# A change to a kernel

A Trainium2 kernel in Tile. Each change is traced through the code before it is run; then its result is given, and at the end why.

## The inputs

From the reference program:

~~~python
D_MODEL = 1024
BATCH = 1
SEQ = 1024
DEPTH = 1
MEM_LEN = 256
HEAD_DIM = 128
ATTN_HEADS = 6
ATTN_KV_HEADS = 2
ATTN_GROUP = ATTN_HEADS // ATTN_KV_HEADS
WINDOW = 128
BLOCK = 128
ROPE_DIM = HEAD_DIM // 4
ROPE_THETA = 500000.0
LRU_WIDTH = 768
LRU_BLOCKS = 6
LRU_BLOCK_W = LRU_WIDTH // LRU_BLOCKS
CONV_WIDTH = 4
CONV_LEFT = CONV_WIDTH // 2
LRU_C = 8.0
MEM_HEADS = 4
N_BRANCH = 3
PEER_HEADS = 8
PEER_KEYS = 128
PEER_EXPERTS = PEER_KEYS * PEER_KEYS
PEER_QDIM = 256
PEER_HALF = PEER_QDIM // 2
PEER_TOPK = 16
PEER_CHUNK = 128
EPS = 1e-6
NEG_INF = -1e30
ATTN_Q_W = ATTN_HEADS * HEAD_DIM
ATTN_KV_W = ATTN_KV_HEADS * HEAD_DIM
MEM_Q_W = MEM_HEADS * HEAD_DIM
GATE_W = N_BRANCH * D_MODEL
IN_W = ATTN_Q_W + 2 * ATTN_KV_W + 2 * LRU_WIDTH + MEM_Q_W + GATE_W
kernel_name = "hybrid_swa_rglru_mem_peer_encoder"
~~~

The reference program's inputs, by name, type and shape:

~~~text
x: float32 [1, 1024, 1024]
mem: float32 [1, 256, 1024]
positions: int32 [1, 1024]
g_mix: float32 [1, 1024]
g_mem: float32 [1, 1024]
w_in: float32 [1, 1024, 6400]
gate_b: float32 [1, 3072]
attn_sink: float32 [1, 6]
conv_w: float32 [1, 4, 768]
conv_b: float32 [1, 768]
lru_wr: float32 [1, 2, 6, 128, 128]
lru_br: float32 [1, 2, 768]
lru_wi: float32 [1, 2, 6, 128, 128]
lru_bi: float32 [1, 2, 768]
lru_lambda: float32 [1, 2, 768]
w_mem_kv: float32 [1, 1024, 1024]
p_attn: float32 [1, 768, 1024]
p_lru: float32 [1, 768, 1024]
p_mem: float32 [1, 512, 1024]
w_out: float32 [1, 1024, 1024]
g_ffn: float32 [1, 1024]
w_peer_q: float32 [1, 1024, 2048]
peer_sub_keys: float32 [1, 8, 2, 128, 128]
peer_u: float32 [1, 16384, 1024]
peer_v: float32 [1, 16384, 1024]
g_final: float32 [1024]
~~~

## The kernel

This version passes the check below. Parts that the changes do not touch are left out, as marked.

~~~python
from contextlib import ExitStack
import numpy as np
import concourse.bass as bass
import concourse.tile as tile
from concourse import mybir
from concourse._compat import with_exitstack
F32 = mybir.dt.float32
F32R = mybir.dt.float32r
BF = mybir.dt.bfloat16
I32 = mybir.dt.int32
U32 = mybir.dt.uint32
AF = mybir.ActivationFunctionType
OP = mybir.AluOpType
AX = mybir.AxisListType
PSUM = bass.MemoryType.PSUM
DRAM = bass.MemoryType.DRAM
T = 1024
D = 1024
DC = D // 128
NT = T // 128
M = 256
HD = 128
SCALE = HD ** -0.5
NEG = -1e30
EPS = 1e-6
NE = 16384
GROUPS = ["ddd", "gdd", "gg"]
BUDS = [((0.0,0.0,0.0),0), ((7.0,5.0,3.0),0), ((8.0,5.0,3.0),1)]
EARLY = 0
FIN = (2, 1)
PTV = (1,)
PTM = (1,)
GEND = 127
OJ = 2
UBE = 4
AOI = 1
GDC = 3.0
HSIDE = ("right", "left", "left")
LROWS = 4
HP = 3000
PB = (3, 2, 3)
PBA = (2, 3, 3)
PBM = (3, 1, 4)
RH = 2
BIG = 1.5 * 2.0 ** 23
RC = 0.5
RBUD = 2.0
WB = {"w_raw": 2, "w_hi": 3, "w_lo": 3}
WQ = {"w_raw": 1, "w_hi": 3, "w_lo": 3}
NHELD = 4
WAITG = 20.0
NS = 2
GS = 1
LO_E, LO_A, LO_B, LO_U, LO_V = "V", "PV", "P", "V", "V"
INP, DIR = False, False
UB = 6
RB = 2
VB = 6
SB = 2
GQ = 4
TG = 32
CQ, CK, CV, CX, CL, CM, CG = 0, 6, 8, 10, 16, 22, 26
BOUND = []
LENS = []
# ... lines 65 to 70 left out
NCAND = _p
@with_exitstack
def encoder_layer(ctx, tc, x, mem, pos, g_mix, g_mem, w_in, gate_b, sink, conv_w, conv_b, lru_wr, lru_br,
# ... lines 74 to 76 left out
    tiles = "".join(GROUPS)
    assert len(tiles) == NT
    ND = tiles.count("d")
    mkes = ExitStack()
    consts = mkes.enter_context(tc.tile_pool(name="consts", bufs=1, side="left"))
    small = ctx.enter_context(tc.tile_pool(name="small", bufs=4, side="right"))
    pes = ExitStack()
    pmm = ptr = pss = None
    def psum_banks(*bufs):
        nonlocal pmm, ptr, pss
        pes.close()
        pmm, ptr, pss = [pes.enter_context(tc.tile_pool(name=name, bufs=n, space=PSUM, reuse_waits="tile"))
                         for name, n in zip(("pmm", "ptr", "pss"), bufs)]
    psum_banks(*PB)
    dram = ctx.enter_context(tc.tile_pool(name="dram", bufs=1, space=DRAM))
    dense_tiles = [t for t in range(NT) if tiles[t] == "d"]
    br_d = dram.tile([16, 128, T], F32, name="br_d")
    xn_d = dram.tile([NT, 128, D], F32, name="xn_d")
    h2_d = dram.tile([NT, 128, D], F32, name="h2_d")
    ht_d = dram.tile([2, 128, DC, T], F32, name="ht_d")
    wl_d = dram.tile([6 * DC + DC + 16, 128, DC, 128], F32, name="wl_d")
    NTG = ND * 128 // TG
    if ND:
        g_d = dram.tile([NTG, 128, 128, TG], F32, name="g_d")
    gs_d = [dram.tile([128, 128, 128], F32, name=f"gs_d{k}") for k in range(NS)]
    def const(name, shape, src, dt=F32, eng=None):
        t = consts.tile(shape, dt, name=name)
        (eng or nc.sync).dma_start(t, src)
        return t
    jp = consts.tile([128, 128], I32, name="jp")
    nc.gpsimd.iota(jp, pattern=[[1, 128]], base=0, channel_multiplier=-1)
    ident = consts.tile([128, 128], F32, name="ident")
    nc.vector.tensor_scalar(ident, jp, 0.0, None, op0=OP.is_equal)
    iota_f = consts.tile([128, 128], F32, name="iota_f")
    nc.gpsimd.iota(iota_f, pattern=[[1, 128]], base=0, channel_multiplier=0, allow_small_or_imprecise_dtypes=True)
    tok_f = consts.tile([128, 1], F32, name="tok_f")
# ... lines 113 to 116 left out
    rx = consts.tile([128, NT], F32, name="rx")
    def rsqrt(v, n, pool, y=None):
        if y is None:
            y = pool.tile([128, n], F32, name="rs_y")
        t = pool.tile([128, n], F32, name="rs_t")
        nc.vector.tensor_scalar(y.bitcast(I32), v.bitcast(I32), -0.5, 1597463007.0, op0=OP.mult, op1=OP.add)
        for _ in range(3):
            nc.vector.tensor_mul(t, y, y)
            nc.vector.scalar_tensor_tensor(t, t, -0.5, v, op0=OP.mult, op1=OP.mult)
            nc.vector.scalar_tensor_tensor(y, t, 1.5, y, op0=OP.add, op1=OP.mult)
        return y
    def rms(xts, junks, pool=None, to=None):
        pool = pool or small
        n = len(xts)
        v = pool.tile([128, n], F32, name="vv")
        for k in range(n):
            nc.scalar.activation(junks[k], xts[k], AF.Square, accum_out=v[:, k:k + 1])
        nc.vector.tensor_scalar(v, v, 1.0 / D, EPS, op0=OP.mult, op1=OP.add)
        return rsqrt(v, n, pool, to)
    def mm3(ps, terms, first=True, last=True):
        n = len(terms)
        for k, (lh, ll, rh, rl) in enumerate(terms):
            s = first and k == 0
            e = last and k == n - 1
            nc.tensor.matmul(ps, lh, rh, start=s, stop=False)
            nc.tensor.matmul(ps, lh, rl, start=False, stop=False)
            nc.tensor.matmul(ps, ll, rh, start=False, stop=e)
    turn = {}
    wpools = []
    def split(hi, lo, raw, engines):
        nc.scalar.activation(hi, raw, AF.Copy)
        k = turn[engines] = turn.get(engines, -1) + 1
        eng = nc.gpsimd if engines[k % len(engines)] == "P" else nc.vector
        eng.tensor_sub(lo, raw, hi)
    def ring(name, shape, dt):
        k = turn[name] = (turn.get(name, -1) + 1) % sum(n[name] for _, n in wpools)
        for pool, n in wpools:
            if k < n[name]:
                return pool.tile(shape, dt, name=name, bufs=n[name])
            k -= n[name]
    def load_w(src, engines, nc_=DC, key=None, again=False):
        his, los = [], []
        for hi, lo, n in load_halves(src, engines, nc_, key, again):
            his += [hi[:, c] for c in range(n)]
            los += [lo[:, c] for c in range(n)]
        return his, los
# ... lines 163 to 179 left out
    def load_w256(wide, src0, src1, engines):
        hi = wide.tile([128, DC, 256], F32R, name="wv_hi", bufs=1)
        lo = wide.tile([128, DC, 256], F32R, name="wv_lo", bufs=1)
        for k, src in enumerate((src0, src1)):
            raw = ring("w_raw", [128, DC, 128], F32)
            nc.sync.dma_start(raw, src)
            split(hi[:, :, k * 128:(k + 1) * 128], lo[:, :, k * 128:(k + 1) * 128], raw, engines)
        return hi, lo
    def transposed(xs, gcol, hi, lo):
        n = len(xs)
        for dc in range(DC):
            p = ptr.tile([128, n, 128], F32, name="tr")
            for k in range(n):
                nc.tensor.transpose(p[:, k], xs[k][:, dc * 128:(dc + 1) * 128], ident)
            pv = p.rearrange("p a b -> p (a b)")
            nc.scalar.activation(hi[:, dc], pv, AF.Copy, scale=gcol[:, dc:dc + 1])
            nc.vector.scalar_tensor_tensor(lo[:, dc], pv, gcol[:, dc:dc + 1], hi[:, dc], op0=OP.mult,
                                           op1=OP.subtract)
    def normed(pool, srcs, to=None, have=None):
        n = len(srcs)
        xt = [pool.tile([128, D], F32, name="xin", bufs=n) for _ in srcs]
        xs = [pool.tile([128, D], F32, name="xs", bufs=n) for _ in srcs]
        for k in range(n):
            nc.sync.dma_start(xt[k], srcs[k])
        r = have if have is not None else rms(xt, xs, to=to)
        for k in range(n):
            nc.vector.tensor_scalar(xs[k], xt[k], r[:, k:k + 1], None, op0=OP.mult)
        return xs
    wp = mkes.enter_context(tc.tile_pool(name="wp", bufs=2, side="left"))
    wpools[:] = [(wp, WB)]
    with ExitStack() as pa:
        ahs = ExitStack()
        ah = ahs.enter_context(tc.tile_pool(name="ah", bufs=1, side="right", reuse_waits="tile"))
        h_hi = ah.tile([128, DC, T], F32R, name="h_hi")
        h_lo = ah.tile([128, DC, T], F32R, name="h_lo")
        def proj(src, evac, wide=2):
            hi, lo = load_w(src, LO_E)
            for nh in range(2):
                ps = pmm.tile([128, 512], F32, name="mm")
                sl = slice(nh * 512, (nh + 1) * 512)
                mm3(ps, [(hi[dc], lo[dc], h_hi[:, dc, sl], h_lo[:, dc, sl]) for dc in range(DC)])
                evac(ps, sl)
        mk = pa.enter_context(tc.tile_pool(name="memkv", bufs=1, side="left", reuse_waits="tile"))
        km = mk.tile([128, 4, M], F32, name="km")
        vm = mk.tile([128, 2, 512], F32, name="vm")
        with tc.tile_pool(name="memx", bufs=1, side="left", reuse_waits="tile") as mp, \
                tc.tile_pool(name="xa", bufs=1, side="left", reuse_waits="tile") as xa:
            m_hi = mp.tile([128, DC, M], F32R, name="m_hi")
            m_lo = mp.tile([128, DC, M], F32R, name="m_lo")
            def tokens(half):
                xs = normed(xa, [x[(half * 4 + k) * 128:(half * 4 + k + 1) * 128] for k in range(4)],
                            to=rx[:, half * 4:half * 4 + 4])
                hs_ = slice(half * 512, (half + 1) * 512)
                transposed(xs, gmix, h_hi[:, :, hs_], h_lo[:, :, hs_])
                nc.sync.dma_start(ht_d[0, :, :, hs_], h_hi[:, :, hs_].bitcast(F32))
                nc.sync.dma_start(ht_d[1, :, :, hs_], h_lo[:, :, hs_].bitcast(F32))
            def mem_k(h):
                hi, lo = load_w(w_mem[h], LO_E)
                ps = pmm.tile([128, M], F32, name="mm")
                mm3(ps, [(hi[dc], lo[dc], m_hi[:, dc], m_lo[:, dc]) for dc in range(DC)])
                nc.scalar.activation(km[:, h], ps, AF.Copy)
            def mem_v(q):
                hi, lo = load_w256(mp, w_mem[4 + 2 * q], w_mem[5 + 2 * q], LO_E)
                for mb in range(2):
                    ps = pmm.tile([128, 256], F32, name="mm")
                    sl = slice(mb * 128, (mb + 1) * 128)
                    mm3(ps, [(m_hi[:, dc, sl], m_lo[:, dc, sl], hi[:, dc], lo[:, dc]) for dc in range(DC)])
                    nc.scalar.activation(vm[:, mb, q * 256:(q + 1) * 256], ps, AF.Copy)
            xs = normed(mp, [mem[k * 128:(k + 1) * 128] for k in range(2)])
            transposed(xs, gmem, m_hi, m_lo)
            tokens(0)
# ... lines 251 to 255 left out
        aq = pa.enter_context(tc.tile_pool(name="aq", bufs=1, side="left", reuse_waits="tile"))
        qT = aq.tile([128, 8, T], F32, name="qT")
        vt = aq.tile([128, NT, 256], F32, name="vt")
        with tc.tile_pool(name="lru", bufs=1, side="left", reuse_waits="tile") as lp, \
                tc.tile_pool(name="lruc", bufs=1, side="left", reuse_waits="tile") as lc:
            wr = lc.tile([128, 2, 6, 128], F32, name="wr")
            nc.sync.dma_start(wr, lru_wr)
            wi = lc.tile([128, 2, 6, 128], F32, name="wi")
            nc.sync.dma_start(wi, lru_wi)
            cw = lc.tile([128, 6, 4], F32, name="cw")
            nc.sync.dma_start(cw, conv_w)
            cb = lc.tile([128, 6], F32, name="cb")
            nc.sync.dma_start(cb, conv_b)
            rb = lc.tile([128, 3, 12], F32, name="rb")
# ... lines 270 to 272 left out
            hb = lc.tile([128, 2, 12], F32, name="hb")
            nc.vector.tensor_scalar(hb, rb[:, 0:2], 0.5, None, op0=OP.mult)
            sp = lc.tile([128, 6, 12], F32, name="sp")
# ... lines 276 to 291 left out
            def conv(b):
                xp = lp.tile([128, T + 3], F32, name="xp")
                nc.gpsimd.memset(xp[:, 0:2], 0.0)
                nc.gpsimd.memset(xp[:, T + 2:T + 3], 0.0)
                proj(w_in[CX + b], lambda ps, sl: nc.scalar.activation(xp[:, sl.start + 2:sl.stop + 2], ps, AF.Copy))
                xc = lp.tile([128, T], F32, name="xc", bufs=2)
                nc.scalar.activation(xc, xp[:, 0:T], AF.Identity, scale=cw[:, b, 0:1], bias=cb[:, b:b + 1])
                for j in range(1, 4):
                    nc.vector.scalar_tensor_tensor(xc, xp[:, j:j + T], cw[:, b, j:j + 1], xc, op0=OP.mult, op1=OP.add)
                return xc
            def gelu_gate(b):
                gl = lp.tile([128, T], F32, name="gl", bufs=2)
                proj(w_in[CL + b], lambda ps, sl: nc.scalar.activation(gl[:, sl], ps, AF.Gelu_apprx_tanh))
                return gl
            def recur(b, xc, gl):
                hs = []
                dirs = []
                for d in range(2):
                    c = d * 6 + b
                    tr = lp.tile([128, T], F32, name="l_r", bufs=2)
                    ti = lp.tile([128, T], F32, name="l_i", bufs=2)
                    for wt, dst, k in ((wr, tr, 0), (wi, ti, 1)):
                        for nh in range(2):
                            ps = pss.tile([128, 512], F32, name="ss")
                            sl = slice(nh * 512, (nh + 1) * 512)
                            nc.tensor.matmul(ps, wt[:, d, b], xc[:, sl], start=True, stop=True)
                            nc.scalar.activation(dst[:, sl], ps, AF.Tanh, scale=0.5, bias=hb[:, k, c:c + 1])
                    th = lp.tile([128, T], F32, name="l_t", bufs=2)
                    nc.scalar.activation(th, tr, AF.Tanh, scale=sp2[:, c:c + 1], bias=sp2[:, c:c + 1])
                    nc.scalar.activation(tr, tr, AF.Exp, scale=sp4n[:, c:c + 1], bias=sp4n[:, c:c + 1])
                    dirs.append((tr, ti, th))
                for d in range(2):
                    tr, ti, th = dirs[d]
                    aa = lp.tile([128, T], F32, name="l_a", bufs=2)
                    nc.vector.tensor_scalar(tr, tr, 0.5, 0.5, op0=OP.mult, op1=OP.add)
                    nc.vector.scalar_tensor_tensor(aa, th, 1.0, tr, op0=OP.add, op1=OP.mult)
                    nc.scalar.activation(th, th, AF.Sqrt)
                    nc.vector.scalar_tensor_tensor(tr, aa, 2.0, tr, op0=OP.subtract, op1=OP.mult)
                    nc.vector.tensor_scalar(aa, tr, -2.0, -1.0, op0=OP.mult, op1=OP.add)
                    nc.vector.scalar_tensor_tensor(ti, ti, 1.0, xc, op0=OP.add, op1=OP.mult)
                    nc.vector.tensor_mul(th, th, tr)
                    nc.vector.tensor_mul(ti, ti, th)
                    if d == 0:
                        nc.vector.tensor_tensor_scan(tr, aa, ti, 0.0, op0=OP.mult, op1=OP.add)
                    else:
                        nc.vector.tensor_tensor_scan(tr[:, ::-1], aa[:, ::-1], ti[:, ::-1], 0.0, op0=OP.mult, op1=OP.add)
                    hs.append(tr)
                nc.vector.tensor_add(hs[0], hs[0], hs[1])
                nc.vector.scalar_tensor_tensor(gl, hs[0], -1.0, gl, op0=OP.mult, op1=OP.mult)
                nc.sync.dma_start(br_d[6 + b], gl)
            xc = conv(0)
            for b in range(6):
                gl = gelu_gate(b)
                after = conv(b + 1) if b < 5 else None
                recur(b, xc, gl)
                xc = after
        with tc.tile_pool(name="rope", bufs=1, side="left", reuse_waits="tile") as rp:
            zero = rp.tile([128, 512], F32, name="zero")
            nc.vector.memset(zero, 0.0)
            for k in range(NS):
                for q in range(8):
                    nc.gpsimd.dma_start(gs_d[k][:, q * 16:q * 16 + 16, :].rearrange("j (a b) t -> j a (b t)", a=4),
                                        zero[:, None, :].to_broadcast([128, 4, 512]))
            pi = rp.tile([32, T], I32, name="pi")
            nc.sync.dma_start(pi, pos.to_broadcast([32, T]))
            cosT = rp.tile([32, T], F32, name="cosT")
            sinT = rp.tile([32, T], F32, name="sinT")
            ang = rp.tile([32, T], F32, name="ang")
            fr = rp.tile([32, 2], F32, name="fr")
            nc.sync.dma_start(fr[:, 0:1], inv_freq)
            nc.sync.dma_start(fr[:, 1:2], sgn)
            nc.vector.tensor_copy(ang, pi)
            nc.vector.tensor_scalar(ang, ang, fr[:, 0:1], None, op0=OP.mult)
            n1 = rp.tile([32, T], F32, name="n1")
            n2 = rp.tile([32, T], F32, name="n2")
            nc.vector.tensor_scalar(n1, ang, float(np.float32(1 / (2 * np.pi))), None, op0=OP.mult)
            big = 1.5 * 2.0 ** 23
            nc.vector.tensor_scalar(n1, n1, big, None, op0=OP.add)
            nc.vector.tensor_scalar(n1, n1, -big, None, op0=OP.add)
            nc.vector.tensor_scalar(n2, n1, big * 4096, None, op0=OP.add)
            nc.vector.tensor_scalar(n2, n2, -big * 4096, None, op0=OP.add)
            nc.vector.tensor_sub(n1, n1, n2)
            rest = 2 * np.pi
            for k in range(3):
                if k < 2:
# ... lines 377 to 380 left out
                rest -= cpart
                for nn in (n2, n1):
                    nc.vector.scalar_tensor_tensor(ang, nn, -cpart, ang, op0=OP.mult, op1=OP.add)
            pif = float(np.float32(3.1415925))
            nc.vector.tensor_scalar(ang, ang, pif, -pif, op0=OP.min, op1=OP.max)
            nc.scalar.activation(sinT, ang, AF.Sin)
            nc.vector.tensor_scalar(sinT, sinT, fr[:, 1:2], None, op0=OP.mult)
            nc.scalar.activation(ang, ang, AF.Abs)
            nc.vector.tensor_scalar(ang, ang, -1.0, float(np.float32(np.pi / 2)), op0=OP.mult, op1=OP.add)
            nc.scalar.activation(cosT, ang, AF.Sin)
            for h in (6, 7, 0, 1, 2, 3, 4, 5):
                def ev(ps, sl, h=h):
                    nc.scalar.activation(qT[:, h, sl], ps, AF.Copy)
                proj(w_in[CQ + h], ev)
                rot = rp.tile([32, T], F32, name="rot", bufs=2)
                nc.sync.dma_start(rot[0:16], qT[16:32, h])
                nc.sync.dma_start(rot[16:32], qT[0:16, h])
                nc.vector.tensor_mul(rot, rot, sinT)
                nc.vector.tensor_mul(qT[0:32, h], qT[0:32, h], cosT)
                nc.vector.tensor_add(qT[0:32, h], qT[0:32, h], rot)
            hi, lo = load_w256(rp, w_in[CV], w_in[CV + 1], LO_E)
            for t in range(NT):
                ps = pmm.tile([128, 256], F32, name="mm")
                sl = slice(t * 128, (t + 1) * 128)
                mm3(ps, [(h_hi[:, dc, sl], h_lo[:, dc, sl], hi[:, dc], lo[:, dc]) for dc in range(DC)])
                nc.scalar.activation(vt[:, t], ps, AF.Copy)
        mp = pa.enter_context(tc.tile_pool(name="mema", bufs=1, side="left", reuse_waits="tile"))
        qm = mp.tile([128, 4, T], F32, name="qm")
        for h in range(4):
            proj(w_in[CM + h], lambda ps, sl, h=h: nc.scalar.activation(qm[:, h, sl], ps, AF.Copy))
        ahs.close()
        keep = ctx.enter_context(tc.tile_pool(name="keep", bufs=1, side="right", reuse_waits="tile"))
        psum_banks(*PBA)
        gbv = keep.tile([128, 24], F32, name="gbv")
        nc.sync.dma_start(gbv, gate_b)
        nc.vector.tensor_scalar(gbv, gbv, 0.5, None, op0=OP.mult)
        bnd = keep.tile([128, 2, 256], BF, name="bnd")
        lens = keep.tile([128, 8, 15], F32, name="lens")
        nc.sync.dma_start(lens.rearrange("p a b -> p (a b)"), len_row.to_broadcast([128, 120]))
        def memory_block(n):
            qs = slice(n * 128, (n + 1) * 128)
            sm = mp.tile([128, 4, M], F32, name="sm", bufs=2)
            st = small.tile([128, 3, 4], F32, name="stm")
            for hh in range(2):
                ps = pss.tile([128, 2, M], F32, name="ss")
                for k in range(2):
                    nc.tensor.matmul(ps[:, k], qm[:, 2 * hh + k, qs], km[:, 2 * hh + k], start=True, stop=True)
                nc.vector.tensor_reduce(out=st[:, 0, 2 * hh:2 * hh + 2], in_=ps, axis=AX.X, op=OP.max)
                nc.vector.tensor_scalar(st[:, 0, 2 * hh:2 * hh + 2], st[:, 0, 2 * hh:2 * hh + 2], -SCALE, None, op0=OP.mult)
# ... lines 430 to 436 left out
            po = pmm.tile([128, 4, 128], F32, name="mm")
            pts = []
            for mb in range(2):
                p = ptr.tile([128, 4, 128], F32, name="tr")
                for h in range(4):
                    nc.tensor.transpose(p[:, h], sm[:, h, mb * 128:(mb + 1) * 128], ident)
                pt = mp.tile([128, 4, 128], F32, name="ptm", bufs=4)
                if mb in PTM:
                    nc.vector.tensor_copy(pt, p)
                else:
                    nc.scalar.activation(pt, p, AF.Copy)
                pts.append(pt)
            for h in range(4):
# ... lines 450 to 452 left out
            ob = mp.tile([128, 4, 128], F32, name="obm", bufs=2)
            nc.vector.tensor_copy(ob, po)
            nc.sync.dma_start(br_d[12:16, :, qs].rearrange("c p t -> p c t"), ob)
        with tc.tile_pool(name="att", bufs=2, side="left", reuse_waits="tile") as ap:
            maskb = ap.tile([128, 384], F32, name="maskb", bufs=1)
# ... lines 458 to 460 left out
            snk = ap.tile([128, 6], F32, name="snk", bufs=1)
            nc.sync.dma_start(snk, sink.to_broadcast([128, 6]))
            bndf = ap.tile([128, 512], F32, name="bndf", bufs=1)
            nc.sync.dma_start(bndf, bounds.to_broadcast([128, 512]))
            nc.vector.tensor_copy(bnd.rearrange("p a b -> p (a b)"), bndf)
            for n in range(NT):
                b0, b1 = max(0, n - 1), min(NT, n + 2)
                W = (b1 - b0) * 128
                off = (b0 - (n - 1)) * 128
                qs = slice(n * 128, (n + 1) * 128)
                for kv in range(2):
                    sp_ = ap.tile([128, 3, 384], F32, name="sp_", bufs=3)
                    for g in range(3):
                        ps = pss.tile([128, 384], F32, name="ss")
# ... lines 475 to 477 left out
                    st = small.tile([128, 5, 3], F32, name="st")
# ... lines 479 to 491 left out
                    po = pmm.tile([128, 384], F32, name="mm")
                    for s in range(b1 - b0):
                        p = ptr.tile([128, 3, 128], F32, name="tr")
                        for g in range(3):
                            nc.tensor.transpose(p[:, g], sp_[:, g, s * 128:(s + 1) * 128], ident)
                        pt = ap.tile([128, 384], F32, name="pt", bufs=3)
# ... lines 498 to 503 left out
                    ob = ap.tile([128, 3, 128], F32, name="ob")
# ... lines 505 to 508 left out
    mk = mkes.enter_context(tc.tile_pool(name="mk", bufs=1, side="left", reuse_waits="tile"))
    rt = ctx.enter_context(tc.tile_pool(name="rt", bufs=1, side="right", reuse_waits="tile"))
# ... lines 511 to 513 left out
    def pump(budget, rows=0):
        credits[0] += budget
        while credits[0] > 0 and background:
            cost = next(background[0], None)
            if cost is None:
                background.pop(0)
            else:
                credits[0] -= cost
        if not background:
            credits[0] = 0.0
        gathers.run(min(rows, EARLY - gathers.done))
    def top_keys(rt, v1, ix, sc):
        s2 = rt.tile([128, 128], F32, name="s2", bufs=2)
        nc.vector.max(out=v1[:, 0:8], in_=sc)
        nc.vector.max_index(ix[:, 0:8], v1[:, 0:8], sc)
        nc.vector.match_replace(out=s2, in_to_replace=v1[:, 0:8], in_values=sc, imm_value=-3e38)
        nc.vector.max(out=v1[:, 8:16], in_=s2)
        nc.vector.max_index(ix[:, 8:16], v1[:, 8:16], s2)
    def routing(rt, t, v1, ix):
        ixf = rt.tile([128, 8, 2, 16], BF, name="ixf")
# ... lines 534 to 536 left out
        cand = rt.tile([128, 8, NCAND], F32, name="cand")
# ... lines 538 to 545 left out
        bv = rt.tile([128, 8, 16], F32, name="bv")
        bp = rt.tile([128, 8, 16], U32, name="bp")
        for h in range(8):
            c2 = rt.tile([128, NCAND], F32, name="c2", bufs=2)
# ... lines 550 to 559 left out
        bpf = rt.tile([128, 8, 16], BF, name="bpf")
# ... lines 561 to 563 left out
        sel = (mk if own else rt).tile([128, 2, 128], F32, name=f"sel{t}" if own else "sel")
        gate = (keep if tiles[t] == "g" else mk).tile([128, 128], F32, name=f"gate{t}")
# ... lines 566 to 568 left out
        pk = rt.tile([128, 8, 15], F32, name="pk")
# ... lines 570 to 575 left out
        st = rt.tile([128, 8, 16], F32, name="stt")
        stb = rt.tile([128, 8, 16], BF, name="stb")
        for h0 in range(0, 8, RH):
            hs = slice(h0, h0 + RH)
            ge = rt.tile([128, RH, 16, 16], BF, name="ge")[:, :, 0:15]
# ... lines 581 to 584 left out
            gx = rt.tile([128, RH, 16, 16], F32, name="gx")[:, :, 0:15]
# ... lines 586 to 602 left out
        for h0 in range(0, 8, RH):
            hs = slice(h0, h0 + RH)
            ge = rt.tile([128, RH, 16, 16], BF, name="ge")
# ... lines 606 to 613 left out
        sm = rt.tile([128, 2, 8], F32, name="gsm")
# ... lines 615 to 620 left out
        if tiles[t] == "g":
            idx = keep.tile([128, 128], I32, name=f"idx{t}")
# ... lines 623 to 625 left out
        elif dense_tiles.index(t) < NS:
            idx = mk.tile([128, 128], I32, name=f"idx{t}")
# ... lines 628 to 634 left out
    def after(ins, other):
        tc.add_manual_dep(ins, other.name, mybir.DependencyInfo(mybir.DependencyClass.Sync, mybir.DependencyReason.DATA),
                          reason="scattered gates")
# ... lines 638 to 640 left out
        before = []
# ... lines 642 to 655 left out
    def merge_group(gi, t0, n):
        N = n * 128
        tok = slice(t0 * 128, t0 * 128 + N)
        BUD, ROWS = BUDS[gi]
        def pool(name, bufs=1):
            return tc.tile_pool(name=name, bufs=bufs, side="left", reuse_waits="tile")
        with pool("wq") as wq, pool("mgm") as mm_, ExitStack() as hps:
            wpools[:] = [(wp, WB), (wq, WQ)]
            turn.update(w_raw=-1, w_hi=-1, w_lo=-1)
            mg = mm_.tile([128, DC, N], F32, name="mg")
            hp = hps.enter_context(tc.tile_pool(name="hp", bufs=1, side=HSIDE[gi], reuse_waits="tile"))
            hh = hp.tile([128, DC, N], F32R, name="hh")
            hl = hp.tile([128, DC, N], F32R, name="hl")
# ... lines 669 to 672 left out
            with pool("mg1") as s1:
                for br, c0, ncx in ((1, 6, 6), (0, 0, 6), (2, 12, 4)):
                    bts = []
                    for c in range(ncx):
                        raw = s1.tile([128, N], F32, name="b_raw", bufs=2)
                        nc.sync.dma_start(raw, br_d[c0 + c, :, tok])
                        bt = s1.tile([128, 2, N], F32R, name="b_hl", bufs=7)
                        split(bt[:, 0], bt[:, 1], raw, LO_E)
                        bts.append(bt)
                    for f in range(DC):
                        hi, lo = load_w(w_in[CG + br * 8 + f], LO_B, DC, br * 8 + f, gi > 0)
                        pg = pmm.tile([128, N], F32, name="mm")
                        mm3(pg, [(hi[dc], lo[dc], hh[:, dc], hl[:, dc]) for dc in range(DC)])
                        sg = s1.tile([128, N], F32, name="sg", bufs=2)
# ... lines 687 to 689 left out
                        pp = pmm.tile([128, N], F32, name="mm")
# ... lines 691 to 698 left out
            with pool("mg2") as s2:
                xn = s2.tile([128, n, D], F32, name="xn")
                for k in range(n):
                    nc.sync.dma_start(xn[:, k], x[(t0 + k) * 128:(t0 + k + 1) * 128])
                with pool("mgh") as sh:
                    mh = sh.tile([128, DC, N], F32R, name="mh")
                    ml = sh.tile([128, DC, N], F32R, name="ml")
# ... lines 706 to 709 left out
                    pos = [pl.tile([128, 512], F32, name="mm" if q < 3 else "ss") for q, pl in enumerate(pls)]
# ... lines 711 to 722 left out
                hp = hps.enter_context(tc.tile_pool(name="hp", bufs=1, side="right", reuse_waits="tile"))
                hh = hp.tile([128, DC, N], F32R, name="hh")
                hl = hp.tile([128, DC, N], F32R, name="hl")
                with pool("mgx") as sx:
                    xss = [sx.tile([128, D], F32, name="xs", bufs=n) for k in range(n)]
                    r = rms([xn[:, k] for k in range(n)], xss)
                    if "g" in GROUPS[gi]:
                        grb = sx.tile([128, D], F32, name="grb")
# ... lines 731 to 745 left out
            with tc.tile_pool(name="mg3", bufs=1, side="right", reuse_waits="tile") as s3:
                v1 = [rt.tile([128, 16, 16], F32, name="v1", bufs=4) for k in range(n)]
                ix = [rt.tile([128, 16, 16], U32, name="ix", bufs=4) for k in range(n)]
                for f in range(16):
                    hi, lo = load_w(w_pq[f], LO_B, DC, 56 + f, gi > 0)
                    ps = pmm.tile([128, N], F32, name="mm")
                    mm3(ps, [(hi[dc], lo[dc], hh[:, dc], hl[:, dc]) for dc in range(DC)])
                    qp = s3.tile([128, N], F32, name="qp", bufs=2)
                    nc.scalar.activation(qp, ps, AF.Copy)
                    skt = s3.tile([128, 128], F32, name="skt", bufs=3)
                    nc.sync.dma_start(skt, subk[:, f])
                    p = pss.tile([128, n, 128], F32, name="ss")
                    for k in range(n):
                        nc.tensor.matmul(p[:, k], qp[:, k * 128:(k + 1) * 128], skt, start=True, stop=True)
                    sc = s3.tile([128, n, 128], F32, name="sc", bufs=3)
# ... lines 761 to 769 left out
    class Gathers:
        def __init__(self, ts):
            self.steps = [(t, ph, q) for t in ts for ph in range(2) for q in range(128)]
            self.issued = self.done = 0
            self.g_final = self.ending = None
            self.u, self.st = {}, {}
            self.ring, self.pos = [None] * UBE, 0
        def buffer(self):
            pool = self.ring[self.pos % len(self.ring)]
            self.pos += 1
            if pool is None:
                return gath.tile([128, D], F32, name="u", bufs=UBE)
            return pool.tile([128, D], F32, name="ux", bufs=UB - UBE)
        def widen(self, pool):
            self.ring, self.pos = [pool] * (UB - UBE) + [None] * UBE, 0
        def issue(self):
# ... lines 786 to 788 left out
            if t not in self.st:
                idx = route[t][0]
                h2 = gath.tile([128, D], F32, name="h2g", bufs=1)
                nc.sync.dma_start(h2, h2_d[t])
                ac = gath.tile([128, 128], F32, name="ac")
# ... lines 794 to 799 left out
        def op(self):
# ... lines 801 to 805 left out
            if ph == 0:
                nc.vector.tensor_tensor_reduce(out=u, in0=u, in1=h2, scale=1.0, scalar=0.0, op0=OP.mult,
                                               op1=OP.add, accum_out=ac[:, q:q + 1])
                if q == 8:
                    acc = self.st[t][3] = gath.tile([128, D], F32, name="accg", bufs=1)
# ... lines 811 to 825 left out
        def finish(self, t, acc, junk):
            v = gath.tile([128, 1], F32, name="vv")
            nc.scalar.activation(junk, acc, AF.Square, accum_out=v)
            for _ in range(FIN[0]):
                yield
            nc.vector.tensor_scalar(v, v, 1.0 / D, EPS, op0=OP.mult, op1=OP.add)
            r = rsqrt(v, 1, gath)
            for _ in range(FIN[1]):
                yield
            nc.vector.scalar_tensor_tensor(acc, acc, r, self.g_final, op0=OP.mult, op1=OP.mult)
            nc.sync.dma_start(out[t * 128:(t + 1) * 128], acc)
        def run(self, n):
            for _ in range(n):
                if self.done < len(self.steps) and self.steps[self.done][0] not in route:
                    return
                while self.issued < min(len(self.steps), self.done + len(self.ring)):
                    if self.steps[self.issued][0] not in route:
                        break
                    self.issue()
                self.op()
    gathers = Gathers([t for t in range(NT) if tiles[t] == "g"])
    def dense_gates(t, d):
        dp = dgs[0]
        yield WAITG
        selT = dp.tile([128, 3, 128], F32, name="selT")
        p = ptr.tile([128, 3, 128], F32, name="tr")
# ... lines 852 to 854 left out
        selN = dp.tile([128, 2, 128], F32, name="selN")
        nc.scalar.activation(selN, selT[:, ::2], AF.Copy, scale=-1.0)
        yield 0.5
        def one_hots(tt):
            oj = dp.tile([128, 4, 128], F32, name="oj", bufs=OJ)
# ... lines 860 to 863 left out
            for r in range(4):
                oi = dp.tile([128, 128], F32, name="oi", bufs=4 * OJ)
# ... lines 866 to 875 left out
        for g in range(128 // TG):
            gs = dp.tile([128, 128, TG], F32, name="gs", bufs=1)
            for q in range(TG // 4):
                p = pss.tile([128, 4, 128], F32, name="ss")
# ... lines 880 to 889 left out
    def dense_experts(ga, late):
# ... lines 891 to 899 left out
        with tc.tile_pool(name="de", bufs=2, side="left", reuse_waits="tile") as dp, \
                tc.tile_pool(name="pacc", bufs=1, space=PSUM, reuse_waits="tile") as pacc, \
                tc.tile_pool(name="pde", bufs=2, space=PSUM, reuse_waits="tile") as pde, \
                tc.manual_schedule():
            for name, shape, bufs, dt in (("c_hi", [128, nd], 2 * SB, F32R), ("c_lo", [128, nd], 2 * SB, F32R),
# ... lines 905 to 907 left out
                dp.tile(shape, dt, name=name, bufs=bufs)
            ga.widen(dp)
            held = {o: pacc.tile([128, 512], F32, name=f"acc{o[0]}{o[1]}") for o in hold}
            accs = dp.tile([128, ND - NHELD // 2, D], F32, name="accs", bufs=1)
            ur, vr, us, cs, vs, gqs = {}, {}, {}, {}, {}, {}
            def load(i):
                if i >= 128:
                    return
                ur[i] = dp.tile([128, DC, 128], F32, name="u_raw", bufs=RB)
                nc.sync.dma_start(ur[i], u_t[i])
            def load_g(i):
                if i >= 128:
                    return
                if i % GS == 0:
                    gq = gqs[i // GS, 0] = dp.tile([128, NS, GS, 128], F32, name="gqs", bufs=3)
                    for k in range(NS):
                        ins = nc.sync.dma_start(gq[:, k], gs_d[k][:, i:i + GS]).ins
                        for other in landed.pop(k, ()):
                            after(ins, other)
                if i % GQ == 0:
                    gq = gqs[i // GQ, 1] = dp.tile([128, (nd - NS * 128) // TG, GQ, TG], F32, name="gq", bufs=2)
                    nc.sync.dma_start(gq, g_d[NS * 128 // TG:NTG, :, i:i + GQ].rearrange("g p i t -> p g i t"))
            def load_v(i, dh):
                if i >= 128:
                    return
                vr[i, dh] = dp.tile([128, 512], F32, name="v_raw", bufs=VB)
                nc.sync.dma_start(vr[i, dh], v_tab[i * 128:(i + 1) * 128, dh * 512:dh * 512 + 512])
            def lows(eng):
                return nc.gpsimd if eng == "P" else nc.vector
            def split_u(i):
                if i >= 128:
                    return None
                raw = ur.pop(i)
                uh = dp.tile([128, DC, 128], F32R, name="u_hi", bufs=2)
                ul = dp.tile([128, DC, 128], F32R, name="u_lo", bufs=2)
                nc.scalar.activation(uh, raw, AF.Copy)
                us[i] = (uh, ul)
                return lambda: lows(LO_U).tensor_sub(ul, raw, uh)
            def split_v(i, dh):
                vh = dp.tile([128, 512], F32R, name="v_hi", bufs=2 * SB)
                vl = dp.tile([128, 512], F32R, name="v_lo", bufs=2 * SB)
                raw = vr.pop((i, dh))
                nc.scalar.activation(vh, raw, AF.Copy)
                vs[i, dh] = (vh, vl)
                return lambda: lows(LO_V).tensor_sub(vl, raw, vh)
            def up(i):
                ps = pde.tile([128, 2, 512], F32, name="pu", bufs=1)
# ... lines 955 to 962 left out
                ge = dp.tile([128, nd], F32, name="ge", bufs=1)
                nc.scalar.activation(ge.rearrange("p (a b) -> p a b", a=2), ps[:, :, :nh], AF.Gelu_apprx_tanh)
                return ge
            def gate(i, ge, k):
                m = NS * 128
                if k == 0:
                    gv = ge[:, :m].rearrange("p (k t) -> p k t", t=128)
                    nc.vector.tensor_mul(gv, gv, gqs[i // GS, 0][:, :, i % GS])
                else:
                    gv = ge[:, m:].rearrange("p (g t) -> p g t", t=TG)
                    nc.vector.tensor_mul(gv, gv, gqs[i // GQ, 1][:, :, i % GQ])
            def high(i, ge):
                cs[i] = (dp.tile([128, nd], F32R, name="c_hi", bufs=2 * SB),
                         dp.tile([128, nd], F32R, name="c_lo", bufs=2 * SB))
                nc.scalar.activation(cs[i][0], ge, AF.Copy)
            def low(i, ge):
                ch, cl = cs[i]
                nc.vector.tensor_sub(cl, ge, ch)
            def down(i0, o, end=False):
# ... lines 982 to 985 left out
                if ps is None:
                    ps = pde.tile([128, 512], F32, name="pv")
# ... lines 988 to 995 left out
                if not DIR:
                    ev = dp.tile([128, 512], F32, name="ev", bufs=3)
# ... lines 998 to 1006 left out
            ga.g_final = dp.tile([128, D], F32, name="gfr", bufs=1)
            nc.sync.dma_start(ga.g_final, g_final.to_broadcast([128, D]))
            credit = 0
            def route_some(budget):
                while budget > 0 and late:
                    cost = next(late[0], None)
                    if cost is None:
                        late.pop(0)
                    else:
                        budget -= cost
# ... lines 1017 to 1070 left out
            junk = dp.tile([128, D], F32, name="u_raw", bufs=RB)
            xts = {k: accs[:, k - NHELD // 2] for k in range(NHELD // 2, ND)}
            for k in range(NHELD // 2):
                xts[k] = dp.tile([128, D], F32, name="ux", bufs=UB - UBE)
                nc.sync.dma_start(xts[k], xn_d[dense_tiles[k]])
            def add_last(k, dh):
                ds_ = slice(dh * 512, dh * 512 + 512)
                nc.vector.tensor_add(xts[k][:, ds_], down(128 - SB, (k, dh), True), xts[k][:, ds_])
            def end(k, r, eng):
                if eng is nc.gpsimd:
                    nc.scalar.activation(xts[k], xts[k], AF.Copy, scale=r)
                    eng.tensor_mul(xts[k], xts[k], ga.g_final)
                else:
                    eng.scalar_tensor_tensor(xts[k], xts[k], r, ga.g_final, op0=OP.mult, op1=OP.mult)
                nc.sync.dma_start(out[dense_tiles[k] * 128:(dense_tiles[k] + 1) * 128], xts[k])
# ... lines 1086 to 1099 left out
    for gi, group in enumerate(GROUPS):
        last = gi == len(GROUPS) - 1
        if last:
            h2k = ctx.enter_context(tc.tile_pool(name="h2k", bufs=1, side="right", reuse_waits="tile"))
            h2_hi = h2k.tile([128, DC, ND * 128], F32R, name="h2_hi")
            h2_lo = h2k.tile([128, DC, ND * 128], F32R, name="h2_lo")
# ... lines 1106 to 1111 left out
        if gi == 0:
            dgs.append(mkes.enter_context(tc.tile_pool(name="dg", bufs=2, side="left", reuse_waits="tile")))
            gath = ctx.enter_context(tc.tile_pool(name="gath", bufs=2, side="right", reuse_waits="tile"))
# ... lines 1115 to 1121 left out
def layout(inp):
    a = {k: np.asarray(v) for k, v in inp.items()}
    ct = np.ascontiguousarray
    def col(v):
        return ct(v.reshape(-1, 128).T)
    def wch(w, n):
        return ct(w.reshape(-1, 128, w.shape[1] // n, n).transpose(2, 1, 0, 3))
# ... lines 1129 to 1133 left out
    len_row = np.tile(np.asarray(LENS[:15], np.float32), 8)[None]
# ... lines 1135 to 1167 left out
_OUTS = [((T, D), "float32")]
def kernel(**inputs):
# ... lines 1170 to 1174 left out
    for name, a in layout(inputs).items():
        arrays[f"in_{name}_dram"] = a
        args.append(nc.dram_tensor(f"in_{name}_dram", a.shape, mybir.dt.from_np(a.dtype), kind="ExternalInput").ap())
    for i, (shape, dtype) in enumerate(_OUTS):
        args.append(nc.dram_tensor(f"out_{i}_dram", shape, mybir.dt.from_np(np.dtype(dtype)), kind="ExternalOutput").ap())
# ... lines 1180 to 1184 left out
~~~

## The check

Each version is built for the chip and then run in the instruction-level simulator with its race detector on. The run must end, and the outputs must be finite and agree with the reference within bounds. A version can fail by a data race, a semaphore race, a deadlock, NaN or inf, wrong values, a read of memory that it has not written, or a refusal by the build. The simulator fills memory that was never written with NaN and refuses most reads of bytes that still belong to an earlier tile. Tile gives a tile its slot at its first write; tiles of one tag take their slots in the order in which the code first writes them, while other ready work may be reordered; a deadlock over slots is found when the kernel is built. The race detector takes semaphore waits and drains, with what follows from them, as order. Queue order serves between TensorE's matmuls and transposes, except in the row-tile case below; on another engine it does not order a compute instruction's write after an earlier compute instruction's read, whatever the distance. It also counts as data races, when nothing orders them, two engines on one PSUM bank and 32-partition quadrant, reads included; two matmuls from different row tiles of one tiling mode into one bank and quadrant; and two Pool instructions in which different Q7 cores both read or both write the same 16 partitions, the cores being counted from each operand's start partition. A wait on an engine's compute instruction covers its earlier compute instructions. Most reads of SBUF or PSUM bytes last written under another tensor's name are refused, padding included.

## Change 1, to the kernel above

~~~diff
--- before.py
+++ after.py
@@ -32,6 +32,7 @@
 PTM = (1,)
 GEND = 127
 OJ = 2
+QM = ((0,), (1,), (2,), (3,), (), ())
 UBE = 4
 AOI = 1
 GDC = 3.0
@@ -253,6 +254,8 @@
             tokens(1)
             for q in range(2):
                 mem_v(q)
+        mp = pa.enter_context(tc.tile_pool(name="mema", bufs=1, side="left", reuse_waits="tile"))
+        qm = mp.tile([128, 4, T], F32, name="qm")
         aq = pa.enter_context(tc.tile_pool(name="aq", bufs=1, side="left", reuse_waits="tile"))
         qT = aq.tile([128, 8, T], F32, name="qT")
         vt = aq.tile([128, NT, 256], F32, name="vt")
@@ -343,6 +346,8 @@
             for b in range(6):
                 gl = gelu_gate(b)
                 after = conv(b + 1) if b < 5 else None
+                for h in QM[b]:
+                    proj(w_in[CM + h], lambda ps, sl, h=h: nc.scalar.activation(qm[:, h, sl], ps, AF.Copy))
                 recur(b, xc, gl)
                 xc = after
         with tc.tile_pool(name="rope", bufs=1, side="left", reuse_waits="tile") as rp:
@@ -404,10 +409,6 @@
                 sl = slice(t * 128, (t + 1) * 128)
                 mm3(ps, [(h_hi[:, dc, sl], h_lo[:, dc, sl], hi[:, dc], lo[:, dc]) for dc in range(DC)])
                 nc.scalar.activation(vt[:, t], ps, AF.Copy)
-        mp = pa.enter_context(tc.tile_pool(name="mema", bufs=1, side="left", reuse_waits="tile"))
-        qm = mp.tile([128, 4, T], F32, name="qm")
-        for h in range(4):
-            proj(w_in[CM + h], lambda ps, sl, h=h: nc.scalar.activation(qm[:, h, sl], ps, AF.Copy))
         ahs.close()
         keep = ctx.enter_context(tc.tile_pool(name="keep", bufs=1, side="right", reuse_waits="tile"))
         psum_banks(*PBA)
~~~

### Trace

1. The diff, hunk by hunk.
 - A constant `QM` maps trips b = 0..5 to heads (0), (1), (2), (3), none, none.
 - Pool `mema` (left, bufs=1) and `qm` [128, 4, 1024] F32 are created after memx/xa close and before `aq`, `lru`, `lruc` and `rope` open.
 - In the LRU loop, `proj(w_in[CM + h])` runs between `conv(b + 1)` and `recur(b)`. It uses tag "mm" in `pmm`, the wp rings, and writes `qm[:, h, sl]`.
 - The old pool, tile and four-trip loop before `ahs.close()` are removed.

2. Names and scope. Does rebinding `mp` break `mem_k` or `mem_v`, which close over it? Their last call is `mem_v(q)`, q = 0, 1, ahead of the rebinding. `memory_block` later reads the `mema` binding, as before. The lambda fixes h with `h=h`. That closes.

3. Coverage of `qm`. Trips 0..3 give heads 0..3, each with nh = 0 and 1, so `qm[:, h, 0:512]` and `[512:1024]` are written for all four heads. `memory_block` reads `qm[:, 2*hh+k, qs]` afterwards, under the same name. Trips 4 and 5 add nothing. No byte is left unwritten.

4. `h_hi`/`h_lo` lifetime. The added `proj` calls precede `ahs.close()`, so their operands are still live.

5. PSUM and rings. `psum_banks(*PB)` gives pmm 3 banks, and one [128, 512] F32 tile is 2048 bytes, one bank. In trip 0 the order is gelu_gate(0), conv(1), head 0, recur(0). Each "mm" tile is evacuated by its own ACT instruction before anything depends on a later one. Between `conv(b + 1)` and `recur`, xc holds two slots and gl two, unchanged. No cycle over slots appears. Each matmul group begins with `start=True` in its own bank.

6. Operand legality. ACT reads PSUM F32 and writes SBUF F32, 512 columns; matmul operands are F32R as in the other projections. Legal.

7. Pool stack. On the left: consts, wp, memkv, mema, aq, then lru and lruc, or rope, or att. All close in reverse order. Order is fine, but `mema` now lies under lru/lruc and rope. Do they fit together?

8. Bytes per partition during the LRU part, before the change:
 - ah: 2 × 32768 = 65536.
 - wp: 8 slots × 4096 = 32768.
 - memkv: 4096 + 4096 = 8192.
 - aq: 32768 + 8192 = 40960.
 - lru: xp 4108, plus xc, gl, l_r, l_i, l_t, l_a at 8192 each = 53260.
 - lruc: 6144 + 6144 + 96 + 24 + 144 + 96 + 288 = 12936 at least.
 - consts printed: 1536 + 4 + 32 = 1572.
 The sum is 215224, without `small`, unseen constants or padding.

9. The Trainium skill's SBUF page gives 224 KiB active (229376 bytes) and about 208 KiB usable (212992) after DMA scratch. The old sum of 215224 exceeds 212992 although the kernel builds. So either the scratch carveout is smaller here (`kernel` is partly left out), or aq's 40960 bytes are not charged while lru is live.

10. First reading: aq is charged from its `tile()` calls. Adding only `qm`, 4 × 4096 = 16384, gives 231608, over the physical 229376 whatever the carveout. With the rest of `mema` (sm 2 × 4096, ptm 4 × 2048, obm 2 × 2048 = 20480) it is 252088.

11. Second reading: aq is charged only when written. LRU then holds 215224 − 40960 + 16384 = 190648, which fits. Rope remains: zero 2048, six [32, T] tiles 24576, fr 8, rot 8192, wv_hi and wv_lo 16384 = 51208. With ah 65536, wp 32768, memkv 8192, aq 40960 and consts 1572 that is 200236. With slots of 4096 for `w_hi` and `w_lo` as in step 8, adding `qm` gives 216620, over 212992. Then only a smaller carveout together with this lazy charging would let it fit. With all of `mema` charged, 237100 at those slots exceeds even 229376.

12. Does old code avoid this? Formerly `mema` opened after lru, lruc and rope had closed: 65536 + 32768 + 8192 + 40960 + 36864 + 1572 = 185892. The move removed that separation, and nothing in the diff shrinks another pool.

13. Races: `qm` is written by ACT and read by TensorE under Tile's waits. The zero fill by `nc.gpsimd.dma_start` is untouched. Nothing found.

14. Weighing: dataflow, slots and PSUM stand. SBUF space is the fault: under whole-pool charging LRU exceeds the physical partition and rope the usual usable size. The forecast is a build refusal for lack of space, with a small remainder for lazy allocation with a reduced scratch.

Verdict before the run: the build refuses it (chance of passing: 11 in 100).

### Result

The version was refused by the build.

~~~text
ValueError: Not enough space for pool "lru" with 52.03125 kb per partition, max_allocated=0 in MemoryType.SB. There was 37.3125 kb per partition left
  Pool allocated at kernel.py:262
  line 1182, in kernel: encoder_layer(tc, *args)
~~~

## Trying a fix

Step 10 found it. The message's 52.03125 kb is "lru" alone (step 8's 53260 bytes, padded); 37.3125 kb remain once all of "mema" and the still unwritten "aq" are charged. A repair must open only `qm` early, and `aq` after LRU, since rope needs room too.

~~~diff
--- before.py
+++ after.py
@@ -255,9 +255,6 @@
             for q in range(2):
                 mem_v(q)
-        mp = pa.enter_context(tc.tile_pool(name="mema", bufs=1, side="left", reuse_waits="tile"))
-        qm = mp.tile([128, 4, T], F32, name="qm")
-        aq = pa.enter_context(tc.tile_pool(name="aq", bufs=1, side="left", reuse_waits="tile"))
-        qT = aq.tile([128, 8, T], F32, name="qT")
-        vt = aq.tile([128, NT, 256], F32, name="vt")
+        mq = pa.enter_context(tc.tile_pool(name="memq", bufs=1, side="left", reuse_waits="tile"))
+        qm = mq.tile([128, 4, T], F32, name="qm")
         with tc.tile_pool(name="lru", bufs=1, side="left", reuse_waits="tile") as lp, \
                 tc.tile_pool(name="lruc", bufs=1, side="left", reuse_waits="tile") as lc:
@@ -351,4 +348,7 @@
                 recur(b, xc, gl)
                 xc = after
+        aq = pa.enter_context(tc.tile_pool(name="aq", bufs=1, side="left", reuse_waits="tile"))
+        qT = aq.tile([128, 8, T], F32, name="qT")
+        vt = aq.tile([128, NT, 256], F32, name="vt")
         with tc.tile_pool(name="rope", bufs=1, side="left", reuse_waits="tile") as rp:
             zero = rp.tile([128, 512], F32, name="zero")
@@ -410,4 +410,5 @@
                 mm3(ps, [(h_hi[:, dc, sl], h_lo[:, dc, sl], hi[:, dc], lo[:, dc]) for dc in range(DC)])
                 nc.scalar.activation(vt[:, t], ps, AF.Copy)
+        mp = pa.enter_context(tc.tile_pool(name="mema", bufs=1, side="left", reuse_waits="tile"))
         ahs.close()
         keep = ctx.enter_context(tc.tile_pool(name="keep", bufs=1, side="right", reuse_waits="tile"))
~~~

With "mema" at 36 kb, "aq" at 40 and `qm` at 16, LRU gets 37.3125 + 36 + 40 - 16 = 97.3125 kb for about 65, and rope gets 57.3125 for about 50. The attention stage holds its former total. `qT` and `vt` are first used in rope, and `memory_block` still finds `mp`. Remaining risks are unseen tiles in left-out lines and slot waits where "aq" now reuses LRU bytes; both look small. Chance of passing: 88 in 100.

The patched version passed the check.

The run confirms the build and the check; the patched version was not run on a chip. The patch cures the fault and keeps the early projections, though no run tested one hunk alone. "A repair must open only `qm` early" is too strong: a smaller LRU and rope could also make room for whole `mema`. In exchange, `qT` and `vt` now wait for the LRU tiles whose bytes they take.

## Why change 1 failed

The build sets aside a pool's full size for as long as it is open, whether or not its tiles have been written; the refusal shows this. Before the change, `mema` opened only after `lru`, `lruc` and `rope` had closed, so it shared their bytes. The printed pools before `lru`, counted as in step 8, come to 185892 bytes, and with the 38208 bytes left they exceed the 212992 of the skill page. That count takes each slot of `w_hi` and `w_lo` at 4096 bytes, and the lines that give their shapes are left out, so it does not show that the page's figure fails here.

On a chip. The build refuses this version, so no program exists and nothing reaches a chip.

The trace in hindsight. The forecast was right. Steps 10 and 12 decided it, and both hold: whole-pool charging, with `mema` no longer apart from `lru`.

Step 2 names `mem_k` among the functions that close over `mp`; of `mem_k` and `mem_v`, only `mem_v` does. Step 9's choice between two explanations does not follow: step 8 takes the slots of `w_hi` and `w_lo` at 4096 bytes though `load_halves` is left out, and with slots of 2048 bytes the old sum would be 202936, within 212992 with `aq` charged whole. The message does not settle the carveout. Step 10's figure for `qm` alone rests on the same slots; with all of `mema`, the sum would be 239800 even with the smaller slots, still over 229376. Step 11's lazy reading was a guess, and the refusal at `lru` dismisses it. The second shortage it named, at `rope`, holds under whole-pool charging, though no run reached it; the patched version avoids it by leaving the rest of `mema` closed until `rope` has ended.

To carry over. When a pool's opening moves earlier, count the whole pool, including tiles first used much later, in the sum of all pools open together at every point where it is now open, and compare each of those sums with the space of a partition.
